# Gated layer combining short convolution, chunked band attention and memory attention

A Trainium2 kernel in Tile, and a series of changes to it. Each change is traced through the code, then its result is given.

The kernel normalises `x`, transposes it, and keeps it in SBUF as the pair `h_hi` and `h_lo`; every large product is the sum of three matmuls over such high and low parts. `unit` streams one 512-column weight slab in steps of `KB` row blocks through `load_w`, accumulates each output in a PSUM tile of tag `mm`, and hands it to an `evac` function. Two head groups of `band`, then the memory heads, run `attend`: scores, a softmax with its maximum, a transpose and the value product. Work that should trail a unit is queued in `later`, counted down once per `products` call and emptied by `flush`. Tags in the pools give each tile its slot, and the tracked reads and writes of tiles order the engines.

## The reference

~~~python
import jax, jax.numpy as jnp
from jax import lax
import numpy as np
D_MODEL = 2048
BATCH = 1
SEQ = 512
DEPTH = 1
CHUNK = 64
N_PREV = 8
N_BAND = N_PREV + 1
MEM_LEN = 256
HEAD_DIM = 128
W_A = 512
CONV_WIDTH = 3
H_B = 8
W_B = H_B * HEAD_DIM
H_M = 4
W_M = H_M * HEAD_DIM
N_BRANCH = 3
MAX_REL = 256
EPS = 1e-6
SPLIT_SIZES = (W_A, W_A, W_A, W_A,
               W_B, W_B, W_B, W_B,
               W_M, W_M,
               D_MODEL, D_MODEL, D_MODEL)
N_IN = sum(SPLIT_SIZES)
kernel_name = "hybrid_gated_conv_chunkattn_memory"
def rms_norm(x, g):
    xf = x.astype(jnp.float32)
    y = xf * lax.rsqrt(jnp.mean(xf * xf, axis=-1, keepdims=True) + EPS)
    return (y * g.astype(jnp.float32)).astype(x.dtype)
def short_conv_mixer(b, c, xin, conv_w):
    u = c * xin
    s = u.shape[1]
    up = jnp.pad(u, ((0, 0), (CONV_WIDTH - 1, 0), (0, 0)))
    y = up[:, 0:s] * conv_w[0]
    for tap in range(1, CONV_WIDTH):
        y = y + up[:, tap:tap + s] * conv_w[tap]
    return b * y
def relative_bias(rel_table):
    j = jnp.arange(N_BAND, dtype=jnp.int32)[:, None, None]
    iq = jnp.arange(CHUNK, dtype=jnp.int32)[None, :, None]
    ik = jnp.arange(CHUNK, dtype=jnp.int32)[None, None, :]
    rel = (N_PREV - j) * CHUNK + iq - ik
    idx = jnp.clip(rel, -MAX_REL, MAX_REL) + MAX_REL
    bias = rel_table[idx]
    return jnp.transpose(bias, (3, 1, 0, 2))[:, None]
def chunk_band_attention(q, k, v, q_g, k_g, rel_table):
    bsz, s, h, dh = q.shape
    nc = s // CHUNK
    q = rms_norm(q, q_g) * (dh ** -0.5)
    k = rms_norm(k, k_g)
    qc = q.reshape(bsz, nc, CHUNK, h, dh)
    pad = ((0, 0), (N_PREV, 0), (0, 0), (0, 0), (0, 0))
    kp = jnp.pad(k.reshape(bsz, nc, CHUNK, h, dh), pad)
    vp = jnp.pad(v.reshape(bsz, nc, CHUNK, h, dh), pad)
    scores = jnp.stack([jnp.einsum('bnqhd,bnkhd->bhnqk', qc, kp[:, j:j + nc])
                        for j in range(N_BAND)], axis=4).astype(jnp.float32)
    scores = scores + relative_bias(rel_table).astype(jnp.float32)
    valid = (jnp.arange(nc)[:, None] - N_PREV + jnp.arange(N_BAND)[None, :]) >= 0
    scores = jnp.where(valid.reshape(1, 1, nc, 1, N_BAND, 1), scores, -1e30)
    p = jax.nn.softmax(scores.reshape(bsz, h, nc, CHUNK, N_BAND * CHUNK), axis=-1)
    p = p.reshape(bsz, h, nc, CHUNK, N_BAND, CHUNK).astype(v.dtype)
    out = jnp.einsum('bhnqk,bnkhd->bnqhd', p[:, :, :, :, 0], vp[:, 0:nc])
    for j in range(1, N_BAND):
        out = out + jnp.einsum('bhnqk,bnkhd->bnqhd', p[:, :, :, :, j], vp[:, j:j + nc])
    return out.reshape(bsz, s, h * dh)
def memory_attention(q, mk, mv, q_g, k_g):
    bsz, s, h, dh = q.shape
    q = rms_norm(q, q_g) * (dh ** -0.5)
    mk = rms_norm(mk, k_g)
    sc = jnp.einsum('bshd,bmhd->bhsm', q, mk).astype(jnp.float32)
    p = jax.nn.softmax(sc, axis=-1).astype(mv.dtype)
    return jnp.einsum('bhsm,bmhd->bshd', p, mv).reshape(bsz, s, h * dh)
def setup_inputs(seed: int = 0) -> dict:
    key = jax.random.key(seed)
    ks = jax.random.split(key, 20)
    f32 = jnp.float32
    nrm = lambda k, shape, scale: jax.random.normal(k, shape, f32) * scale
    return {
        "x": nrm(ks[0], (BATCH, SEQ, D_MODEL), 1.0),
        "mem": nrm(ks[1], (BATCH, MEM_LEN, D_MODEL), 1.0),
        "norm_g": 1.0 + nrm(ks[2], (DEPTH, D_MODEL), 0.02),
        "w_in": nrm(ks[3], (DEPTH, D_MODEL, N_IN), D_MODEL ** -0.5),
        "b_gate": nrm(ks[4], (DEPTH, N_BRANCH, D_MODEL), 0.02),
        "conv_w": nrm(ks[5], (DEPTH, CONV_WIDTH, W_A), CONV_WIDTH ** -0.5),
        "q_norm_g": 1.0 + nrm(ks[6], (DEPTH, HEAD_DIM), 0.02),
        "k_norm_g": 1.0 + nrm(ks[7], (DEPTH, HEAD_DIM), 0.02),
        "rel_table": nrm(ks[8], (DEPTH, 2 * MAX_REL + 1, H_B), 0.5),
        "mem_norm_g": 1.0 + nrm(ks[9], (DEPTH, D_MODEL), 0.02),
        "w_mem_kv": nrm(ks[10], (DEPTH, D_MODEL, 2 * W_M), D_MODEL ** -0.5),
        "mq_norm_g": 1.0 + nrm(ks[11], (DEPTH, HEAD_DIM), 0.02),
        "mk_norm_g": 1.0 + nrm(ks[12], (DEPTH, HEAD_DIM), 0.02),
        "w_branch_a": nrm(ks[13], (DEPTH, W_A, D_MODEL), W_A ** -0.5),
        "w_branch_b": nrm(ks[14], (DEPTH, W_B, D_MODEL), W_B ** -0.5),
        "w_branch_m": nrm(ks[15], (DEPTH, W_M, D_MODEL), W_M ** -0.5),
        "w_out": nrm(ks[16], (DEPTH, D_MODEL, D_MODEL), (2.0 * DEPTH * D_MODEL) ** -0.5),
    }
def reference(x, mem, norm_g, w_in, b_gate, conv_w, q_norm_g, k_norm_g, rel_table,
              mem_norm_g, w_mem_kv, mq_norm_g, mk_norm_g, w_branch_a, w_branch_b,
              w_branch_m, w_out):
    bsz, s, _ = x.shape
    offsets = np.cumsum(SPLIT_SIZES)[:-1].tolist()
    for l in range(DEPTH):
        h = rms_norm(x, norm_g[l])
        proj = h @ w_in[l]
        (a_b, a_c, a_x, a_z, q, k, v, b_z, mq, m_z,
         g_a, g_b, g_m) = jnp.split(proj, offsets, axis=-1)
        ya = short_conv_mixer(a_b, a_c, a_x, conv_w[l]) * jax.nn.silu(a_z)
        ya = ya @ w_branch_a[l]
        yb = chunk_band_attention(q.reshape(bsz, s, H_B, HEAD_DIM),
                                  k.reshape(bsz, s, H_B, HEAD_DIM),
                                  v.reshape(bsz, s, H_B, HEAD_DIM),
                                  q_norm_g[l], k_norm_g[l], rel_table[l])
        yb = (yb * jax.nn.silu(b_z)) @ w_branch_b[l]
        mkv = rms_norm(mem, mem_norm_g[l]) @ w_mem_kv[l]
        mk, mv = jnp.split(mkv, 2, axis=-1)
        ym = memory_attention(mq.reshape(bsz, s, H_M, HEAD_DIM),
                              mk.reshape(bsz, MEM_LEN, H_M, HEAD_DIM),
                              mv.reshape(bsz, MEM_LEN, H_M, HEAD_DIM),
                              mq_norm_g[l], mk_norm_g[l])
        ym = (ym * jax.nn.silu(m_z)) @ w_branch_m[l]
        merged = (jax.nn.sigmoid(g_a + b_gate[l, 0]) * ya
                  + jax.nn.sigmoid(g_b + b_gate[l, 1]) * yb
                  + jax.nn.sigmoid(g_m + b_gate[l, 2]) * ym)
        x = x + merged @ w_out[l]
    return x
_drawn_inputs = setup_inputs
def setup_inputs(seed=0):
    import zlib
    import numpy as np
    out = dict(_drawn_inputs(seed))
    spreads = {}
    factors = {'norm_g': 5.846,
     'b_gate': 8.0,
     'q_norm_g': 64.0,
     'k_norm_g': 64.0,
     'rel_table': 35.968,
     'mem_norm_g': 64.0,
     'mq_norm_g': 64.0,
     'mk_norm_g': 64.0}
    for name, (base, spread) in spreads.items():
        noise = np.random.default_rng([zlib.crc32(name.encode()), seed]).standard_normal(out[name].shape)
        drawn = base * np.exp(spread * noise) if base else spread * noise
        out[name] = __import__('jax').numpy.asarray(drawn.astype(out[name].dtype))
    for name, factor in factors.items():
        out[name] = (out[name] * factor).astype(out[name].dtype)
    return out
~~~

## The kernel

This version passes the check below.

~~~python
from contextlib import ExitStack
import numpy as np
import concourse.bass as bass
import concourse.tile as tile
from concourse import mybir
from concourse.masks import make_identity
from concourse._compat import with_exitstack
F32 = mybir.dt.float32
F32R = mybir.dt.float32r
BF16 = mybir.dt.bfloat16
AF = mybir.ActivationFunctionType
ALU = mybir.AluOpType
AX = mybir.AxisListType
PSUM = bass.MemoryType.PSUM
P = 128
D = 2048
S = 512
MEM = 256
NK = D // P
NT = S // P
NMT = MEM // P
DH = 128
HB = 8
HM = 4
KB = 2
EPS = 1e-6
NEG = -1.0e30
ZLEN = 639
A_B, A_C, A_X, A_Z = 0, 512, 1024, 1536
C_Q, C_K, C_V, C_BZ = 2048, 3072, 4096, 5120
C_MQ, C_MZ = 6144, 6656
G_A, G_B, G_M = 7168, 9216, 11264
@with_exitstack
def trunk_layer(ctx: ExitStack, tc, x, mem, gx, gm, w_in, w_kv, bg, cw, hg, relz, w_a, w_b, w_m, w_o, out):
    nc = tc.nc
    cst = ctx.enter_context(tc.tile_pool(name="cst", bufs=1))
    big = ctx.enter_context(tc.tile_pool(name="big", bufs=1))
    wst = ctx.enter_context(tc.tile_pool(name="wst", bufs=2))
    tmp = ctx.enter_context(tc.tile_pool(name="tmp", bufs=2))
    sml = ctx.enter_context(tc.tile_pool(name="sml", bufs=4))
    ps_mm = ctx.enter_context(tc.tile_pool(name="ps_mm", bufs=4, space=PSUM))
    ps_at = ctx.enter_context(tc.tile_pool(name="ps_at", bufs=1, space=PSUM))
    dram = ctx.enter_context(tc.tile_pool(name="dram", bufs=2, space=bass.MemoryType.DRAM))
    ident = cst.tile([P, P], F32, name="ident")
    make_identity(nc, ident)
    mhalf = cst.tile([P, 8], F32, name="mhalf")
    nc.vector.memset(mhalf, -0.5)
    gm_sb = cst.tile([P, NK], F32, name="gm_sb")
    gx_sb = cst.tile([P, NK], F32, name="gx_sb")
    bg_sb = cst.tile([P, 3, NK], F32, name="bg_sb")
    cw_sb = cst.tile([P, 3, 4], F32, name="cw_sb")
    hg_sb = cst.tile([P, 4], F32, name="hg_sb")
    def unit_tile(i, name, dtype=F32):
        return big.tile([P, 4, S], dtype, tag=f"u{i}", name=name)
    def rstd_of(ss, n, scale, name):
        v = sml.tile([P, n], F32, tag="rv", name=f"v_{name}")
        nc.vector.tensor_scalar(v, ss, scale, EPS, ALU.mult, ALU.add)
        r = sml.tile([P, n], F32, tag="rr", name=f"r_{name}")
        nc.gpsimd.tensor_tensor(r, v, mhalf[:, :n], op=ALU.pow)
        t = sml.tile([P, n], F32, tag="rt", name=f"t_{name}")
        nc.vector.tensor_mul(t, r, r)
        nc.vector.tensor_mul(t, t, v)
        nc.vector.tensor_scalar(t, t, -0.5, 1.5, ALU.mult, ALU.add)
        nc.vector.tensor_mul(r, r, t)
        return r
    def norm_load(src, t, u, name):
        xt = big.tile([P, 4, S], F32, tag=f"u{u}", name=f"{name}{t}")
        for j in range(4):
            nc.sync.dma_start(xt[:, j, :], src[t * P:(t + 1) * P, j * S:(j + 1) * S])
        return xt
    def norm_tile(xt, t, g_sb, put, name):
        ss4 = sml.tile([P, 4], F32, tag="ss4", name=f"ss4_{name}{t}")
        for j in range(4):
            junk = tmp.tile([P, S], BF16, tag="sq", name=f"junk_{name}{t}_{j}", bufs=1)
            nc.scalar.activation(junk, xt[:, j, :], AF.Square, accum_out=ss4[:, j:j + 1])
        ss = sml.tile([P, 1], F32, tag="ss", name=f"ss_{name}{t}")
        nc.vector.tensor_reduce(ss, ss4, axis=AX.X, op=ALU.add)
        r = rstd_of(ss, 1, 1.0 / D, f"{name}{t}")
        for k4 in range(4):
            nc.vector.tensor_scalar_mul(xt[:, k4, :], xt[:, k4, :], r)
            pt = ps_at.tile([P, S], F32, tag="Q", name=f"pt_{name}{t}_{k4}")
            for j in range(4):
                nc.tensor.transpose(pt[:, j * P:(j + 1) * P], xt[:, k4, j * P:(j + 1) * P], ident)
            hs = tmp.tile([P, 4, P], F32, tag="hs", name=f"hs_{name}{t}_{k4}", bufs=4)
            nc.vector.tensor_tensor(
                hs, pt.rearrange("p (j c) -> p j c", j=4),
                g_sb[:, 4 * k4:4 * k4 + 4].unsqueeze(2).broadcast_to([P, 4, P]), op=ALU.mult)
            hi, lo = put(k4, t)
            nc.scalar.copy(hi, hs)
            nc.gpsimd.tensor_tensor(lo, hs, hi.bitcast(F32), op=ALU.subtract)
    def load_w(slab, k0, name, dst=None):
        raw = wst.tile([P, KB, 512], F32, tag="raw", name=f"raw_{name}_{k0}", bufs=3)
        nc.sync.dma_start(raw, slab[k0 * P:(k0 + KB) * P, :].rearrange("(k p) n -> p k n", p=P))
        if dst is None:
            hi = wst.tile([P, KB, 512], F32R, tag="whi", name=f"whi_{name}_{k0}")
            lo = wst.tile([P, KB, 512], F32R, tag="wlo", name=f"wlo_{name}_{k0}")
        else:
            hi, lo = dst[:, 0:KB, :], dst[:, KB:2 * KB, :]
        nc.scalar.copy(hi, raw)
        nc.vector.tensor_tensor(lo, raw, hi.bitcast(F32), op=ALU.subtract)
        return hi, lo
    later = []
    def tick():
        for e in later:
            e[0] -= 1
        while later and later[0][0] <= 0:
            later.pop(0)[1]()
    def flush():
        while later:
            later.pop(0)[1]()
    prev = [None]
    order = mybir.DependencyInfo(mybir.DependencyClass.NoSync, mybir.DependencyReason.DATA)
    def products(ps, c, k0, nk, w, act, chan):
        whi, wlo = w
        cs = slice(c * P, (c + 1) * P)
        for kk in range(KB):
            k = k0 + kk
            ahi, alo = act(k)
            if chan:
                ops = ((whi[:, kk, cs], ahi), (whi[:, kk, cs], alo), (wlo[:, kk, cs], ahi))
            else:
                ops = ((ahi[:, cs], whi[:, kk, :]), (ahi[:, cs], wlo[:, kk, :]), (alo[:, cs], whi[:, kk, :]))
            for i, (l, r) in enumerate(ops):
                ins = nc.tensor.matmul(ps, l, r, start=(k == 0 and i == 0), stop=(k == nk - 1 and i == 2))
                if i == 0 and kk == 0 and prev[0] is not None:
                    tc.add_manual_dep(ins.ins, prev[0], order, reason="products in order")
        prev[0] = ins.ins.name
        tick()
    def unit(name, slab, nk, act, evac, chan=True, nc_out=4):
        pss = [None] * nc_out
        for k0 in range(0, nk, KB):
            w = load_w(slab, k0, name)
            for c in range(nc_out):
                if k0 == 0:
                    pss[c] = ps_mm.tile([P, S], F32, tag="mm", name=f"ps_{name}_{c}")
                products(pss[c], c, k0, nk, w, act, chan)
                if k0 + KB == nk:
                    evac(c, pss[c])
    def qk_evac(name, gcol, dst):
        def evac(c, ps):
            raw = tmp.tile([P, 4, DH], F32, tag="hs", name=f"raw_{name}{c}", bufs=4)
            nc.scalar.copy(raw, ps.rearrange("p (h d) -> p h d", h=4))
            sq = tmp.tile([P, 4, DH], F32, tag="sq", name=f"sq_{name}{c}", bufs=1)
            nc.gpsimd.tensor_tensor(sq, raw, raw, op=ALU.mult)
            ss = sml.tile([P, 4], F32, tag="ss4", name=f"ss_{name}{c}")
            nc.vector.tensor_reduce(ss, sq, axis=AX.X, op=ALU.add)
            r = rstd_of(ss, 4, 1.0 / DH, f"{name}{c}")
            nc.vector.tensor_tensor(raw, raw, r.unsqueeze(2).broadcast_to([P, 4, DH]), op=ALU.mult)
            def turn():
                pt = ps_at.tile([P, 4, P], F32, tag="Q", name=f"pq_{name}{c}")
                for h in range(4):
                    nc.tensor.transpose(pt[:, h, :], raw[:, h, :], ident)
                nc.scalar.mul(dst[:, :, c * P:(c + 1) * P], pt, gcol)
            later.append([6, turn])
        return evac
    def split_to(hi, lo, f):
        nc.scalar.copy(hi, f)
        nc.gpsimd.tensor_tensor(lo, f, hi.bitcast(F32), op=ALU.subtract)
    def silu_evac(name, dst):
        def evac(c, ps):
            sg = tmp.tile([P, S], F32, tag="sig", name=f"sl_{name}{c}", bufs=4)
            nc.scalar.activation(sg, ps, AF.Sigmoid)
            nc.vector.tensor_mul(dst[:, c, :], ps, sg)
        return evac
    def attend(name, qT, kT, v_of, nkeys, bias, gate, yhi, ylo):
        po = ps_at.tile([P, S], F32, tag="O", name=f"po_{name}")
        for t in range(NT):
            n = nkeys(t)
            psc = ps_at.tile([P, S], F32, tag="S", name=f"psc_{name}_{t}")
            nc.tensor.matmul(psc[:, :n], qT[:, t * P:(t + 1) * P], kT[:, :n], start=True, stop=True)
            p = tmp.tile([P, S], F32, tag="p", name=f"p_{name}_{t}")
            nm = sml.tile([P, 1], F32, tag="nm", name=f"nm_{name}_{t}")
            rs = sml.tile([P, 1], F32, tag="rs", name=f"rs_{name}_{t}")
            if bias is not None:
                nc.vector.tensor_tensor_reduce(p[:, :n], psc[:, :n], bias[:, S - n:], -1.0, 3.0e38, ALU.add, ALU.min, nm)
                nc.scalar.activation(p[:, :n], p[:, :n], AF.Exp, bias=nm, scale=-1.0, accum_out=rs)
            else:
                nc.vector.tensor_reduce(nm, psc[:, :n], axis=AX.X, op=ALU.max, negate=True)
                nc.scalar.activation(p[:, :n], psc[:, :n], AF.Exp, bias=nm, accum_out=rs)
            ri = sml.tile([P, 1], F32, tag="ri", name=f"ri_{name}_{t}")
            nc.vector.reciprocal(ri, rs)
            nc.vector.tensor_scalar_mul(p[:, :n], p[:, :n], ri)
            ptp = ps_at.tile([P, S], F32, tag="T", name=f"ptp_{name}_{t}")
            for kt in range(n // P):
                nc.tensor.transpose(ptp[:, kt * P:(kt + 1) * P], p[:, kt * P:(kt + 1) * P], ident)
            pT = tmp.tile([P, S], F32, tag="pT", name=f"pT_{name}_{t}")
            nc.scalar.copy(pT[:, :n], ptp[:, :n])
            for kt in range(n // P):
                nc.tensor.matmul(po[:, t * P:(t + 1) * P], v_of(kt), pT[:, kt * P:(kt + 1) * P],
                                 start=(kt == 0), stop=(kt == n // P - 1))
        yf = tmp.tile([P, S], F32, tag="yf", name=f"yf_{name}")
        nc.vector.tensor_mul(yf, po, gate)
        split_to(yhi, ylo, yf)
    nc.sync.dma_start(gx_sb, gx)
    h_hi = big.tile([P, NK, S], F32R, tag="hh", name="h_hi")
    h_lo = big.tile([P, NK, S], F32R, tag="hl", name="h_lo")
    def put_h(k4, t):
        ts = slice(t * P, (t + 1) * P)
        return h_hi[:, 4 * k4:4 * k4 + 4, ts], h_lo[:, 4 * k4:4 * k4 + 4, ts]
    def hT(k):
        return h_hi[:, k, :], h_lo[:, k, :]
    def slab(c0):
        return w_in[:, c0:c0 + 512]
    xts = [norm_load(x, 0, 6, "x")]
    norm_tile(xts[0], 0, gx_sb, put_h, "x")
    w0 = []
    for i in range(NK // KB):
        dst = None if i < 2 else unit_tile(i - 2, f"w0_{i}", F32R)
        w0.append(load_w(slab(C_V), i * KB, "v0", dst))
        if i in (2, 4, 6):
            t = i // 2
            xts.append(norm_load(x, t, (6, 7, 8, 6)[t], "x"))
            if t == 1:
                nc.sync.dma_start(gm_sb, gm)
                nc.sync.dma_start(hg_sb, hg)
                nc.sync.dma_start(bg_sb, bg)
                nc.sync.dma_start(cw_sb, cw)
    qg = cst.tile([P, 4], F32, name="qg")
    nc.vector.tensor_scalar_mul(qg, hg_sb, float(DH) ** -0.5)
    v_sb = [unit_tile(9, "v0"), None]
    for t in range(NT):
        ps = ps_mm.tile([P, S], F32, tag="mm", name=f"ps_v0_{t}")
        for i in range(NK // KB):
            products(ps, t, i * KB, NK, w0[i], hT, False)
            if i == 0 and t + 1 < NT:
                norm_tile(xts[t + 1], t + 1, gx_sb, put_h, "x")
        nc.scalar.copy(v_sb[0][:, t, :], ps)
    yb = []
    def band(g, uq, uk, uz, uh, ul, uv=None):
        if uv is not None:
            v_sb[g] = unit_tile(uv, f"v{g}")
            unit(f"v{g}", slab(C_V + 512 * g), NK, hT, lambda c, ps: nc.scalar.copy(v_sb[g][:, c, :], ps), chan=False)
        q_sb = unit_tile(uq, f"q{g}")
        unit(f"q{g}", slab(C_Q + 512 * g), NK, hT, qk_evac(f"q{g}", qg[:, 0:1], q_sb), chan=False)
        k_sb = unit_tile(uk, f"k{g}")
        unit(f"k{g}", slab(C_K + 512 * g), NK, hT, qk_evac(f"k{g}", hg_sb[:, 1:2], k_sb), chan=False)
        sbz = unit_tile(uz, f"sbz{g}")
        unit(f"bz{g}", slab(C_BZ + 512 * g), NK, hT, silu_evac(f"bz{g}", sbz))
        flush()
        yh, yl = unit_tile(uh, f"yb_hi{g}", F32R), unit_tile(ul, f"yb_lo{g}", F32R)
        yb.append((yh, yl))
        for j in range(4):
            h = 4 * g + j
            bias = tmp.tile([P, S], F32, tag="bias", name=f"bias{h}")
            skew = dram.tile([P, ZLEN], F32, tag="skew", name=f"skew{h}")
            nc.sync.dma_start(skew, relz[h:h + 1, :].broadcast_to([P, ZLEN]))
            nc.sync.dma_start(bias, bass.AP(tensor=skew.tensor, offset=skew.offset + 127, ap=[[ZLEN - 1, P], [1, S]]))
            nc.vector.memset(bias[0:64, S - 64:], NEG)
            attend(f"b{h}", q_sb[:, j, :], k_sb[:, j, :], lambda kt, j=j: v_sb[g][:, kt, j * DH:(j + 1) * DH],
                   lambda t: (t + 1) * P, bias, sbz[:, j, :], yh[:, j, :], yl[:, j, :])
    band(0, 0, 1, 2, 3, 4)
    band(1, 6, 7, 8, 0, 1, uv=5)
    mq = unit_tile(10, "mq")
    unit("mq", slab(C_MQ), NK, hT, qk_evac("mq", qg[:, 2:3], mq), chan=False)
    def put_mem(k4, t):
        i, j = k4 // 2, (k4 % 2) * 4
        ts = slice(t * P, (t + 1) * P)
        return mT[i][:, j:j + 4, ts], mT[2 + i][:, j:j + 4, ts]
    def memT(k):
        return mT[k // 8][:, k % 8, :], mT[2 + k // 8][:, k % 8, :]
    mts = [norm_load(mem, 0, 9, "mem")]
    mT = [unit_tile(5 + i, f"memT{i}", F32R).rearrange("p a (b m) -> p (a b) m", m=MEM) for i in range(4)]
    def mem_norm(t):
        norm_tile(mts[t], t, gm_sb, put_mem, "mem")
        if t + 1 < NMT:
            mts.append(norm_load(mem, t + 1, 9, "mem"))
    later.append([8, lambda: mem_norm(0)])
    later.append([16, lambda: mem_norm(1)])
    smz = unit_tile(2, "smz")
    unit("mz", slab(C_MZ), NK, hT, silu_evac("mz", smz))
    flush()
    mkv = unit_tile(9, "mkv")
    mkT = mkv[:, 0:2, :].rearrange("p a (b m) -> p (a b) m", m=MEM)
    mv = mkv[:, 2:4, :]
    unit("mk", w_kv[:, 0:512], NK, memT, qk_evac("mk", hg_sb[:, 3:4], mkT), chan=False, nc_out=NMT)
    unit("mv", w_kv[:, 512:1024], NK, memT, lambda c, ps: nc.scalar.copy(mv[:, c, :], ps), chan=False, nc_out=NMT)
    flush()
    ym_hi, ym_lo = unit_tile(5, "ym_hi", F32R), unit_tile(6, "ym_lo", F32R)
    for h in range(HM):
        attend(f"m{h}", mq[:, h, :], mkT[:, h, :], lambda kt, h=h: mv[:, kt, h * DH:(h + 1) * DH],
               lambda t: MEM, None, smz[:, h, :], ym_hi[:, h, :], ym_lo[:, h, :])
    mg = [None] * 4
    def gate_and_branch(br, gi, gc, wbr, nk, act, first, fin):
        sigs = [None] * 4
        def gate_evac(c, ps):
            sigs[c] = tmp.tile([P, S], F32, tag="sig", name=f"sg_{br}_{gi}_{c}", bufs=4)
            j = 4 * gi + c
            bi = "abm".index(br)
            nc.scalar.activation(sigs[c], ps, AF.Sigmoid, bias=bg_sb[:, bi, j:j + 1])
        def branch_evac(c, ps):
            if first:
                nc.vector.tensor_mul(mg[gi][:, c, :], ps, sigs[c])
                return
            nc.vector.tensor_mul(sigs[c], ps, sigs[c])
            nc.gpsimd.tensor_tensor(mg[gi][:, c, :], mg[gi][:, c, :], sigs[c], op=ALU.add)
            if fin is not None:
                split_to(fin[0][:, c, :], fin[1][:, c, :], mg[gi][:, c, :])
        unit(f"g{br}{gi}", slab(gc + 512 * gi), NK, hT, gate_evac)
        unit(f"w{br}{gi}", wbr[:, 512 * gi:512 * (gi + 1)], nk, act, branch_evac)
    def act_b(k):
        return yb[k // 4][0][:, k % 4, :], yb[k // 4][1][:, k % 4, :]
    for gi in range(4):
        mg[gi] = unit_tile((7, 8, 9, 10)[gi], f"mg{gi}")
        gate_and_branch("b", gi, G_B, w_b, HB, act_b, True, None)
    saz = unit_tile(0, "saz")
    unit("az", slab(A_Z), NK, hT, silu_evac("az", saz))
    u_sb = unit_tile(1, "u_sb")
    unit("ac", slab(A_C), NK, hT, lambda c, ps: nc.scalar.copy(u_sb[:, c, :], ps))
    def conv_evac(c, ps):
        u = u_sb[:, c, :]
        nc.vector.tensor_mul(u, ps, u)
        y = tmp.tile([P, S], F32, tag="yf", name=f"cv{c}")
        nc.vector.tensor_scalar_mul(y, u, cw_sb[:, 2, c:c + 1])
        nc.vector.scalar_tensor_tensor(y[:, 1:], u[:, :S - 1], cw_sb[:, 1, c:c + 1], y[:, 1:], ALU.mult, ALU.add)
        nc.vector.scalar_tensor_tensor(y[:, 2:], u[:, :S - 2], cw_sb[:, 0, c:c + 1], y[:, 2:], ALU.mult, ALU.add)
        nc.gpsimd.tensor_tensor(saz[:, c, :], saz[:, c, :], y, op=ALU.mult)
    unit("ax", slab(A_X), NK, hT, conv_evac)
    ya_hi, ya_lo = unit_tile(3, "ya_hi", F32R), unit_tile(4, "ya_lo", F32R)
    def ab_evac(c, ps):
        y = tmp.tile([P, S], F32, tag="yf", name=f"ya{c}")
        nc.vector.tensor_mul(y, ps, saz[:, c, :])
        split_to(ya_hi[:, c, :], ya_lo[:, c, :], y)
    unit("ab", slab(A_B), NK, hT, ab_evac)
    for gi in range(4):
        gate_and_branch("a", gi, G_A, w_a, 4, lambda k: (ya_hi[:, k, :], ya_lo[:, k, :]), False, None)
    mh = []
    for gi in range(4):
        a, b = ((0, 1), (2, 3), (4, 7), (8, 9))[gi]
        mh.append((unit_tile(a, f"mh{gi}", F32R), unit_tile(b, f"ml{gi}", F32R)))
        gate_and_branch("m", gi, G_M, w_m, HM, lambda k: (ym_hi[:, k, :], ym_lo[:, k, :]), False, mh[gi])
    def act_o(k):
        return mh[k // 4][0][:, k % 4, :], mh[k // 4][1][:, k % 4, :]
    for n in range(4):
        ns = slice(512 * n, 512 * (n + 1))
        xr = unit_tile((6, 10)[n % 2], f"xr{n}")
        nc.sync.dma_start(xr, x[:, ns].rearrange("(t p) n -> p t n", p=P))
        def o_evac(c, ps, ns=ns, xr=xr):
            nc.vector.tensor_add(xr[:, c, :], xr[:, c, :], ps)
            nc.sync.dma_start(out[c * P:(c + 1) * P, ns], xr[:, c, :])
        unit(f"o{n}", w_o[:, ns], NK, act_o, o_evac, chan=False)
_cache = {}
def kernel(x, mem, norm_g, w_in, b_gate, conv_w, q_norm_g, k_norm_g, rel_table,
           mem_norm_g, w_mem_kv, mq_norm_g, mk_norm_g, w_branch_a, w_branch_b, w_branch_m, w_out):
    import concourse.bacc as bacc
    from concourse.bass_utils import run_bass_kernel_spmd as run
    def cols(v, n):
        return np.ascontiguousarray(np.asarray(v).reshape(n, P).T)
    rev = np.asarray(rel_table)[0, ::-1, :].T
    relz = np.concatenate([np.repeat(rev[:, :1], 255, axis=1), rev[:, :384]], axis=1)
    ins = {
        "x": np.asarray(x)[0],
        "mem": np.asarray(mem)[0],
        "gx": cols(norm_g, NK),
        "gm": cols(mem_norm_g, NK),
        "w_in": np.asarray(w_in)[0],
        "w_kv": np.asarray(w_mem_kv)[0],
        "bg": np.asarray(b_gate)[0].reshape(3, NK, P).transpose(2, 0, 1),
        "cw": np.asarray(conv_w)[0].reshape(3, 4, P).transpose(2, 0, 1),
        "hg": np.stack([np.asarray(g)[0] for g in (q_norm_g, k_norm_g, mq_norm_g, mk_norm_g)], axis=1),
        "relz": relz,
        "w_a": np.asarray(w_branch_a)[0],
        "w_b": np.asarray(w_branch_b)[0],
        "w_m": np.asarray(w_branch_m)[0],
        "w_o": np.asarray(w_out)[0],
    }
    nc = bacc.Bacc("TRN2", target_bir_lowering=False, num_devices=1, dynamic_dma_scratch_size=2048)
    arrays, args = {}, []
    for name, a in ins.items():
        a = np.ascontiguousarray(a)
        arrays[f"in_{name}"] = a
        args.append(nc.dram_tensor(f"in_{name}", a.shape, mybir.dt.from_np(a.dtype), kind="ExternalInput").ap())
    args.append(nc.dram_tensor("out_y", (S, D), F32, kind="ExternalOutput").ap())
    with tile.TileContext(nc) as tc:
        trunk_layer(tc, *args)
    r = run(nc, [arrays], core_ids=[0])
    return r.results[0]["out_y"].reshape(1, S, D)
~~~

## The check

Each version is built for the chip and then run in the instruction-level simulator with its race detector on. The run must end, and the outputs must be finite and agree with the reference within bounds. A version can fail by a data race (a PSUM bank conflict among them), a semaphore race, a deadlock, NaN or inf, wrong values, a read of memory that it has not written, or a refusal by the build. The simulator fills memory that was never written with NaN and refuses most reads of bytes that still belong to an earlier tile. Tile gives a tile its slot at its first write; tiles of one tag take their slots in the order in which the code first writes them, while other ready work may be reordered; a deadlock over slots is found when the kernel is built.

## Change 1, to the kernel above

~~~diff
--- before.py
+++ after.py
@@ -37,7 +37,7 @@
     big = ctx.enter_context(tc.tile_pool(name="big", bufs=1))
     wst = ctx.enter_context(tc.tile_pool(name="wst", bufs=2))
     tmp = ctx.enter_context(tc.tile_pool(name="tmp", bufs=2))
-    sml = ctx.enter_context(tc.tile_pool(name="sml", bufs=4))
+    sml = ctx.enter_context(tc.tile_pool(name="sml", bufs=3))
     ps_mm = ctx.enter_context(tc.tile_pool(name="ps_mm", bufs=4, space=PSUM))
     ps_at = ctx.enter_context(tc.tile_pool(name="ps_at", bufs=1, space=PSUM))
     dram = ctx.enter_context(tc.tile_pool(name="dram", bufs=2, space=bass.MemoryType.DRAM))
@@ -151,7 +151,7 @@
                 for h in range(4):
                     nc.tensor.transpose(pt[:, h, :], raw[:, h, :], ident)
                 nc.scalar.mul(dst[:, :, c * P:(c + 1) * P], pt, gcol)
-            later.append([6, turn])
+            later.append([8 + 4 * c, turn])
         return evac
     def split_to(hi, lo, f):
         nc.scalar.copy(hi, f)
@@ -317,7 +317,7 @@
     unit("ax", slab(A_X), NK, hT, conv_evac)
     ya_hi, ya_lo = unit_tile(3, "ya_hi", F32R), unit_tile(4, "ya_lo", F32R)
     def ab_evac(c, ps):
-        y = tmp.tile([P, S], F32, tag="yf", name=f"ya{c}")
+        y = tmp.tile([P, S], F32, tag="sig", name=f"ya{c}", bufs=4)
         nc.vector.tensor_mul(y, ps, saz[:, c, :])
         split_to(ya_hi[:, c, :], ya_lo[:, c, :], y)
     unit("ab", slab(A_B), NK, hT, ab_evac)
~~~

It cuts the `sml` pool to three slots per tag, delays each `turn` in `qk_evac` by `8 + 4 * c` ticks, and moves `ab_evac`'s `y` to tag `sig`. Two things are to be checked: whether every queued `turn` reads its `raw` before a later tile needs that `hs` slot, and whether three `sml` slots cover all statistics alive at once.

`qk_evac` appends `[8 + 4 * c, turn]`, and every `products` call ticks once. When a four-output unit ends, the counters stand at 5, 10, 15 and 20. The next unit makes 32 calls and reaches its first `evac` at call 29, so all four `turn` calls, whose transposes are the last readers of `raw`, are traced before another `raw` is asked for. In `mz` both `mem_norm` entries sit behind the last `turn` and start at call 20, so their `hs` tiles follow it. After `mk` the counters are 7 and 12, inside the 16 calls of `mv`. Each of the four `hs` slots is freed by earlier code.

`rstd_of` takes one `rv`, `rr` and `rt`, and `r` is last read by a multiply in the same evacuation or `norm_tile`. `turn` reads `raw`, `ident`, its own `pt` and `gcol`, a `cst` column, and no `sml` tile. `attend` needs one `nm`, `rs` and `ri` per `t`. Tiles of `ss4` and `ss` are last read by the reduction in `norm_tile` or by `rstd_of`. One live tile per tag meets three slots.

`ab_evac` asks `sig` with `bufs=4`, as `silu_evac` and `gate_evac` do, and `split_to` reads `y` at once.

Verdict: it passes the check.

Result: the version passed the check.

## Change 2, on top of change 1

~~~diff
--- before.py
+++ after.py
@@ -92,8 +92,8 @@
         raw = wst.tile([P, KB, 512], F32, tag="raw", name=f"raw_{name}_{k0}", bufs=3)
         nc.sync.dma_start(raw, slab[k0 * P:(k0 + KB) * P, :].rearrange("(k p) n -> p k n", p=P))
         if dst is None:
-            hi = wst.tile([P, KB, 512], F32R, tag="whi", name=f"whi_{name}_{k0}")
-            lo = wst.tile([P, KB, 512], F32R, tag="wlo", name=f"wlo_{name}_{k0}")
+            hi = wst.tile([P, KB, 512], F32R, tag="whi", name=f"whi_{name}_{k0}", bufs=3)
+            lo = wst.tile([P, KB, 512], F32R, tag="wlo", name=f"wlo_{name}_{k0}", bufs=3)
         else:
             hi, lo = dst[:, 0:KB, :], dst[:, KB:2 * KB, :]
         nc.scalar.copy(hi, raw)
@@ -188,7 +188,7 @@
             for kt in range(n // P):
                 nc.tensor.matmul(po[:, t * P:(t + 1) * P], v_of(kt), pT[:, kt * P:(kt + 1) * P],
                                  start=(kt == 0), stop=(kt == n // P - 1))
-        yf = tmp.tile([P, S], F32, tag="yf", name=f"yf_{name}")
+        yf = tmp.tile([P, S], F32, tag="yf", name=f"yf_{name}", bufs=1)
         nc.vector.tensor_mul(yf, po, gate)
         split_to(yhi, ylo, yf)
     nc.sync.dma_start(gx_sb, gx)
@@ -202,29 +202,77 @@
     def slab(c0):
         return w_in[:, c0:c0 + 512]
     xts = [norm_load(x, 0, 6, "x")]
-    norm_tile(xts[0], 0, gx_sb, put_h, "x")
+    early = slice((NT - 1) * P, NT * P)
+    xg = unit_tile(10, "xg")
+    ss4 = sml.tile([P, 4], F32, tag="ss4", name="ss4_x0")
+    for k4 in range(4):
+        ks = slice(4 * k4, 4 * k4 + 4)
+        pt = ps_at.tile([P, 4, P], F32, tag="STOQ"[k4], name=f"pt_x0_{k4}")
+        for j in range(4):
+            nc.tensor.transpose(pt[:, j, :], xts[0][:, k4, j * P:(j + 1) * P], ident)
+        xk = xg[:, k4, :].rearrange("p (j c) -> p j c", j=4)
+        nc.vector.tensor_tensor(xk, pt, gx_sb[:, ks].unsqueeze(2).broadcast_to([P, 4, P]), op=ALU.mult)
+        nc.scalar.copy(h_hi[:, ks, early], xk)
+        nc.vector.tensor_tensor(h_lo[:, ks, early], xk, h_hi[:, ks, early].bitcast(F32), op=ALU.subtract)
     w0 = []
-    for i in range(NK // KB):
-        dst = None if i < 2 else unit_tile(i - 2, f"w0_{i}", F32R)
-        w0.append(load_w(slab(C_V), i * KB, "v0", dst))
-        if i in (2, 4, 6):
-            t = i // 2
-            xts.append(norm_load(x, t, (6, 7, 8, 6)[t], "x"))
-            if t == 1:
-                nc.sync.dma_start(gm_sb, gm)
-                nc.sync.dma_start(hg_sb, hg)
-                nc.sync.dma_start(bg_sb, bg)
-                nc.sync.dma_start(cw_sb, cw)
+    def load0(i):
+        w0.append(load_w(slab(C_V), i * KB, "v0", None if i < 2 else unit_tile(i - 2, f"w0_{i}", F32R)))
+    def hT0(k):
+        return h_hi[:, k, early], h_lo[:, k, early]
+    v_sb = [unit_tile(9, "v0"), None]
+    pss = [None] * NT
+    def run0(t, i):
+        if i == 0:
+            pss[t] = ps_mm.tile([P, S], F32, tag="mm", name=f"ps_v0_{t}")
+        products(pss[t], 0 if t == 0 else t, i * KB, NK, w0[i], hT if t else hT0, False)
+    for i in range(3):
+        load0(i)
+        run0(0, i)
+    for j in range(4):
+        junk = tmp.tile([P, S], BF16, tag="sq", name=f"junk_x0_{j}", bufs=1)
+        nc.scalar.activation(junk, xts[0][:, j, :], AF.Square, accum_out=ss4[:, j:j + 1])
+    xts.append(norm_load(x, 1, 7, "x"))
+    norm_tile(xts[1], 1, gx_sb, put_h, "x")
+    for i in range(3, 5):
+        load0(i)
+        run0(0, i)
+    ss0 = sml.tile([P, 1], F32, tag="ss", name="ss_x0")
+    nc.vector.tensor_reduce(ss0, ss4, axis=AX.X, op=ALU.add)
+    r0 = cst.tile([P, 1], F32, name="r0")
+    nc.vector.tensor_copy(r0, rstd_of(ss0, 1, 1.0 / D, "x0"))
+    xts.append(norm_load(x, 2, 8, "x"))
+    norm_tile(xts[2], 2, gx_sb, put_h, "x")
+    for i in range(5):
+        run0(1, i)
+    for i in range(5, 8):
+        load0(i)
+        run0(0, i)
+    nc.scalar.mul(v_sb[0][:, 0, :], pss[0], r0)
+    for i in range(5, 8):
+        run0(1, i)
+    nc.scalar.copy(v_sb[0][:, 1, :], pss[1])
+    xts.append(norm_load(x, 3, 6, "x"))
+    norm_tile(xts[3], 3, gx_sb, put_h, "x")
+    nc.sync.dma_start(gm_sb, gm)
+    nc.sync.dma_start(hg_sb, hg)
+    nc.sync.dma_start(bg_sb, bg)
+    nc.sync.dma_start(cw_sb, cw)
+    for t in (2, 3):
+        for i in range(8):
+            run0(t, i)
+        nc.scalar.copy(v_sb[0][:, t, :], pss[t])
     qg = cst.tile([P, 4], F32, name="qg")
     nc.vector.tensor_scalar_mul(qg, hg_sb, float(DH) ** -0.5)
-    v_sb = [unit_tile(9, "v0"), None]
-    for t in range(NT):
-        ps = ps_mm.tile([P, S], F32, tag="mm", name=f"ps_v0_{t}")
-        for i in range(NK // KB):
-            products(ps, t, i * KB, NK, w0[i], hT, False)
-            if i == 0 and t + 1 < NT:
-                norm_tile(xts[t + 1], t + 1, gx_sb, put_h, "x")
-        nc.scalar.copy(v_sb[0][:, t, :], ps)
+    rb = tmp.tile([P, P], F32, tag="sq", name="rb", bufs=1)
+    nc.vector.tensor_scalar(rb, ident, 0.0, r0, ALU.mult, ALU.add)
+    rrow = ps_at.tile([P, P], F32, tag="S", name="rrow")
+    nc.tensor.matmul(rrow, rb, ident, start=True, stop=True)
+    for k4 in range(4):
+        xk = xg[:, k4, :].rearrange("p (j c) -> p j c", j=4)
+        nc.vector.tensor_tensor(xk, xk, rrow.unsqueeze(1).broadcast_to([P, 4, P]), op=ALU.mult)
+        hi, lo = put_h(k4, 0)
+        nc.scalar.copy(hi, xk)
+        nc.gpsimd.tensor_tensor(lo, xk, hi.bitcast(F32), op=ALU.subtract)
     yb = []
     def band(g, uq, uk, uz, uh, ul, uv=None):
         if uv is not None:
@@ -264,8 +312,8 @@
         norm_tile(mts[t], t, gm_sb, put_mem, "mem")
         if t + 1 < NMT:
             mts.append(norm_load(mem, t + 1, 9, "mem"))
-    later.append([8, lambda: mem_norm(0)])
-    later.append([16, lambda: mem_norm(1)])
+    later.append([22, lambda: mem_norm(0)])
+    later.append([27, lambda: mem_norm(1)])
     smz = unit_tile(2, "smz")
     unit("mz", slab(C_MZ), NK, hT, silu_evac("mz", smz))
     flush()
~~~

It starts the first value projection on unnormalised x columns parked in `early`, rescales by `r0`, deepens `whi` and `wlo` to three slots, gives attention's `yf` `bufs=1`, and delays `mem_norm`. Two things are to be checked: whether all tile-0 products read the `early` columns before `norm_tile` for tile 3 overwrites them, and whether every `yf` request agrees on a slot count that fits SBUF.

`early` is columns 384 to 511, and `run0(0, i)` reads them through `hT0`. Its eight calls stand at i = 0–2, 3–4 and 5–7, all above `norm_tile(xts[3], 3, gx_sb, put_h, "x")`, whose `put_h(k4, 3)` names the same columns. Tiles 1 and 2 write columns 128 to 383 only. Dependencies follow code order, so the copy into `h_hi` and the subtraction into `h_lo` wait for all tile-0 matmuls. This place holds.

`attend` now requests `yf` with `bufs=1`, and runs twelve times: eight band heads and four memory heads. `conv_evac` still says `y = tmp.tile([P, S], F32, tag="yf", name=f"cv{c}")`, without `bufs`, so it takes the default of `tmp`, which is 2. `ab_evac` uses `sig` and has no part in this.

All tiles of a tag share one set of slots. When `unit("ax", slab(A_X), NK, hT, conv_evac)` evacuates c = 0, its `tile` call asks two slots of a tag already fixed at one. No byte on the chip is endangered; the pool simply has two sizes for one tag, and the build stops at that request.

Verdict: the build refuses it.

Result: the version was refused by the build.

~~~text
AssertionError: In a pool, same tags must have the same bufs, align_bytes and offset, but bufs 2 != 1 or align_bytes 32 != 32 or offset None != None for yf
  line 422, in kernel: trunk_layer(tc, *args)
  line 365, in trunk_layer: unit("ax", slab(A_X), NK, hT, conv_evac)
  line 138, in unit: evac(c, pss[c])
  line 360, in conv_evac: y = tmp.tile([P, S], F32, tag="yf", name=f"cv{c}")
~~~

## Change 3, on top of change 1

~~~diff
--- before.py
+++ after.py
@@ -92,8 +92,8 @@
         raw = wst.tile([P, KB, 512], F32, tag="raw", name=f"raw_{name}_{k0}", bufs=3)
         nc.sync.dma_start(raw, slab[k0 * P:(k0 + KB) * P, :].rearrange("(k p) n -> p k n", p=P))
         if dst is None:
-            hi = wst.tile([P, KB, 512], F32R, tag="whi", name=f"whi_{name}_{k0}")
-            lo = wst.tile([P, KB, 512], F32R, tag="wlo", name=f"wlo_{name}_{k0}")
+            hi = wst.tile([P, KB, 512], F32R, tag="whi", name=f"whi_{name}_{k0}", bufs=3)
+            lo = wst.tile([P, KB, 512], F32R, tag="wlo", name=f"wlo_{name}_{k0}", bufs=3)
         else:
             hi, lo = dst[:, 0:KB, :], dst[:, KB:2 * KB, :]
         nc.scalar.copy(hi, raw)
@@ -188,7 +188,7 @@
             for kt in range(n // P):
                 nc.tensor.matmul(po[:, t * P:(t + 1) * P], v_of(kt), pT[:, kt * P:(kt + 1) * P],
                                  start=(kt == 0), stop=(kt == n // P - 1))
-        yf = tmp.tile([P, S], F32, tag="yf", name=f"yf_{name}")
+        yf = tmp.tile([P, S], F32, tag="yf", name=f"yf_{name}", bufs=1)
         nc.vector.tensor_mul(yf, po, gate)
         split_to(yhi, ylo, yf)
     nc.sync.dma_start(gx_sb, gx)
@@ -202,29 +202,77 @@
     def slab(c0):
         return w_in[:, c0:c0 + 512]
     xts = [norm_load(x, 0, 6, "x")]
-    norm_tile(xts[0], 0, gx_sb, put_h, "x")
+    early = slice((NT - 1) * P, NT * P)
+    xg = unit_tile(10, "xg")
+    ss4 = sml.tile([P, 4], F32, tag="ss4", name="ss4_x0")
+    for k4 in range(4):
+        ks = slice(4 * k4, 4 * k4 + 4)
+        pt = ps_at.tile([P, 4, P], F32, tag="STOQ"[k4], name=f"pt_x0_{k4}")
+        for j in range(4):
+            nc.tensor.transpose(pt[:, j, :], xts[0][:, k4, j * P:(j + 1) * P], ident)
+        xk = xg[:, k4, :].rearrange("p (j c) -> p j c", j=4)
+        nc.vector.tensor_tensor(xk, pt, gx_sb[:, ks].unsqueeze(2).broadcast_to([P, 4, P]), op=ALU.mult)
+        nc.scalar.copy(h_hi[:, ks, early], xk)
+        nc.vector.tensor_tensor(h_lo[:, ks, early], xk, h_hi[:, ks, early].bitcast(F32), op=ALU.subtract)
     w0 = []
-    for i in range(NK // KB):
-        dst = None if i < 2 else unit_tile(i - 2, f"w0_{i}", F32R)
-        w0.append(load_w(slab(C_V), i * KB, "v0", dst))
-        if i in (2, 4, 6):
-            t = i // 2
-            xts.append(norm_load(x, t, (6, 7, 8, 6)[t], "x"))
-            if t == 1:
-                nc.sync.dma_start(gm_sb, gm)
-                nc.sync.dma_start(hg_sb, hg)
-                nc.sync.dma_start(bg_sb, bg)
-                nc.sync.dma_start(cw_sb, cw)
+    def load0(i):
+        w0.append(load_w(slab(C_V), i * KB, "v0", None if i < 2 else unit_tile(i - 2, f"w0_{i}", F32R)))
+    def hT0(k):
+        return h_hi[:, k, early], h_lo[:, k, early]
+    v_sb = [unit_tile(9, "v0"), None]
+    pss = [None] * NT
+    def run0(t, i):
+        if i == 0:
+            pss[t] = ps_mm.tile([P, S], F32, tag="mm", name=f"ps_v0_{t}")
+        products(pss[t], 0 if t == 0 else t, i * KB, NK, w0[i], hT if t else hT0, False)
+    for i in range(3):
+        load0(i)
+        run0(0, i)
+    for j in range(4):
+        junk = tmp.tile([P, S], BF16, tag="sq", name=f"junk_x0_{j}", bufs=1)
+        nc.scalar.activation(junk, xts[0][:, j, :], AF.Square, accum_out=ss4[:, j:j + 1])
+    xts.append(norm_load(x, 1, 7, "x"))
+    norm_tile(xts[1], 1, gx_sb, put_h, "x")
+    for i in range(3, 5):
+        load0(i)
+        run0(0, i)
+    ss0 = sml.tile([P, 1], F32, tag="ss", name="ss_x0")
+    nc.vector.tensor_reduce(ss0, ss4, axis=AX.X, op=ALU.add)
+    r0 = cst.tile([P, 1], F32, name="r0")
+    nc.vector.tensor_copy(r0, rstd_of(ss0, 1, 1.0 / D, "x0"))
+    xts.append(norm_load(x, 2, 8, "x"))
+    norm_tile(xts[2], 2, gx_sb, put_h, "x")
+    for i in range(5):
+        run0(1, i)
+    for i in range(5, 8):
+        load0(i)
+        run0(0, i)
+    nc.scalar.mul(v_sb[0][:, 0, :], pss[0], r0)
+    for i in range(5, 8):
+        run0(1, i)
+    nc.scalar.copy(v_sb[0][:, 1, :], pss[1])
+    xts.append(norm_load(x, 3, 6, "x"))
+    norm_tile(xts[3], 3, gx_sb, put_h, "x")
+    nc.sync.dma_start(gm_sb, gm)
+    nc.sync.dma_start(hg_sb, hg)
+    nc.sync.dma_start(bg_sb, bg)
+    nc.sync.dma_start(cw_sb, cw)
+    for t in (2, 3):
+        for i in range(8):
+            run0(t, i)
+        nc.scalar.copy(v_sb[0][:, t, :], pss[t])
     qg = cst.tile([P, 4], F32, name="qg")
     nc.vector.tensor_scalar_mul(qg, hg_sb, float(DH) ** -0.5)
-    v_sb = [unit_tile(9, "v0"), None]
-    for t in range(NT):
-        ps = ps_mm.tile([P, S], F32, tag="mm", name=f"ps_v0_{t}")
-        for i in range(NK // KB):
-            products(ps, t, i * KB, NK, w0[i], hT, False)
-            if i == 0 and t + 1 < NT:
-                norm_tile(xts[t + 1], t + 1, gx_sb, put_h, "x")
-        nc.scalar.copy(v_sb[0][:, t, :], ps)
+    rb = tmp.tile([P, P], F32, tag="sq", name="rb", bufs=1)
+    nc.vector.tensor_scalar(rb, ident, 0.0, r0, ALU.mult, ALU.add)
+    rrow = ps_at.tile([P, P], F32, tag="S", name="rrow")
+    nc.tensor.matmul(rrow, rb, ident, start=True, stop=True)
+    for k4 in range(4):
+        xk = xg[:, k4, :].rearrange("p (j c) -> p j c", j=4)
+        nc.vector.tensor_tensor(xk, xk, rrow.unsqueeze(1).broadcast_to([P, 4, P]), op=ALU.mult)
+        hi, lo = put_h(k4, 0)
+        nc.scalar.copy(hi, xk)
+        nc.gpsimd.tensor_tensor(lo, xk, hi.bitcast(F32), op=ALU.subtract)
     yb = []
     def band(g, uq, uk, uz, uh, ul, uv=None):
         if uv is not None:
@@ -264,8 +312,8 @@
         norm_tile(mts[t], t, gm_sb, put_mem, "mem")
         if t + 1 < NMT:
             mts.append(norm_load(mem, t + 1, 9, "mem"))
-    later.append([8, lambda: mem_norm(0)])
-    later.append([16, lambda: mem_norm(1)])
+    later.append([22, lambda: mem_norm(0)])
+    later.append([27, lambda: mem_norm(1)])
     smz = unit_tile(2, "smz")
     unit("mz", slab(C_MZ), NK, hT, silu_evac("mz", smz))
     flush()
@@ -309,7 +357,7 @@
     def conv_evac(c, ps):
         u = u_sb[:, c, :]
         nc.vector.tensor_mul(u, ps, u)
-        y = tmp.tile([P, S], F32, tag="yf", name=f"cv{c}")
+        y = tmp.tile([P, S], F32, tag="sig", name=f"cv{c}", bufs=4)
         nc.vector.tensor_scalar_mul(y, u, cw_sb[:, 2, c:c + 1])
         nc.vector.scalar_tensor_tensor(y[:, 1:], u[:, :S - 1], cw_sb[:, 1, c:c + 1], y[:, 1:], ALU.mult, ALU.add)
         nc.vector.scalar_tensor_tensor(y[:, 2:], u[:, :S - 2], cw_sb[:, 0, c:c + 1], y[:, 2:], ALU.mult, ALU.add)
@@ -317,7 +365,7 @@
     unit("ax", slab(A_X), NK, hT, conv_evac)
     ya_hi, ya_lo = unit_tile(3, "ya_hi", F32R), unit_tile(4, "ya_lo", F32R)
     def ab_evac(c, ps):
-        y = tmp.tile([P, S], F32, tag="sig", name=f"ya{c}", bufs=4)
+        y = tmp.tile([P, S], F32, tag="yf", name=f"ya{c}")
         nc.vector.tensor_mul(y, ps, saz[:, c, :])
         split_to(ya_hi[:, c, :], ya_lo[:, c, :], y)
     unit("ab", slab(A_B), NK, hT, ab_evac)
~~~

It starts the first value projection on unnormalised x columns, rescales by `r0`, deepens `whi`/`wlo`, delays `mem_norm`, sets attention's `yf` to `bufs=1`, and swaps the tags of `conv_evac`'s and `ab_evac`'s `y`. Two things are to be checked: whether the `yf` requests in `attend` and `ab_evac` agree on a slot count that fits SBUF, and whether `rrow` carries each token's `r0` along its free dimension.

`attend` requests `yf` with `bufs=1` for eight band heads and four memory heads, all traced before the convolution branch. `conv_evac` has moved to `sig` with `bufs=4`, the count that `silu_evac` and `gate_evac` give. `ab_evac` has moved back: `y = tmp.tile([P, S], F32, tag="yf", name=f"ya{c}")` names no `bufs`, and `tmp` was opened with `bufs=2`.

One tag owns one set of slots, so `yf` is fixed at one by the first head. `unit("ab", slab(A_B), NK, hT, ab_evac)` calls its evacuation for c = 0 in the eighth weight step, and that `tile` call asks for two. Whether the bytes fit is not reached, because no single count exists to size the tag by. The chip would suffer no hazard; the pool refuses the request.

`rb` is `ident` times 0 plus `r0`, so row p holds `r0[p]` in all 128 columns. The matmul forms `rb` transposed times `ident`, and element (m, n) is `r0[n]`. Every partition of `rrow` thus carries the token scales along its free dimension, as `xk` needs. That part is right, but the build ends at `ya0`.

Verdict: the build refuses it.

Result: the version was refused by the build.

~~~text
AssertionError: In a pool, same tags must have the same bufs, align_bytes and offset, but bufs 2 != 1 or align_bytes 32 != 32 or offset None != None for yf
  line 422, in kernel: trunk_layer(tc, *args)
  line 371, in trunk_layer: unit("ab", slab(A_B), NK, hT, ab_evac)
  line 138, in unit: evac(c, pss[c])
  line 368, in ab_evac: y = tmp.tile([P, S], F32, tag="yf", name=f"ya{c}")
~~~

## Change 4, on top of change 1

~~~diff
--- before.py
+++ after.py
@@ -92,8 +92,8 @@
         raw = wst.tile([P, KB, 512], F32, tag="raw", name=f"raw_{name}_{k0}", bufs=3)
         nc.sync.dma_start(raw, slab[k0 * P:(k0 + KB) * P, :].rearrange("(k p) n -> p k n", p=P))
         if dst is None:
-            hi = wst.tile([P, KB, 512], F32R, tag="whi", name=f"whi_{name}_{k0}")
-            lo = wst.tile([P, KB, 512], F32R, tag="wlo", name=f"wlo_{name}_{k0}")
+            hi = wst.tile([P, KB, 512], F32R, tag="whi", name=f"whi_{name}_{k0}", bufs=3)
+            lo = wst.tile([P, KB, 512], F32R, tag="wlo", name=f"wlo_{name}_{k0}", bufs=3)
         else:
             hi, lo = dst[:, 0:KB, :], dst[:, KB:2 * KB, :]
         nc.scalar.copy(hi, raw)
@@ -188,7 +188,7 @@
             for kt in range(n // P):
                 nc.tensor.matmul(po[:, t * P:(t + 1) * P], v_of(kt), pT[:, kt * P:(kt + 1) * P],
                                  start=(kt == 0), stop=(kt == n // P - 1))
-        yf = tmp.tile([P, S], F32, tag="yf", name=f"yf_{name}")
+        yf = tmp.tile([P, S], F32, tag="yf", name=f"yf_{name}", bufs=1)
         nc.vector.tensor_mul(yf, po, gate)
         split_to(yhi, ylo, yf)
     nc.sync.dma_start(gx_sb, gx)
@@ -264,8 +264,8 @@
         norm_tile(mts[t], t, gm_sb, put_mem, "mem")
         if t + 1 < NMT:
             mts.append(norm_load(mem, t + 1, 9, "mem"))
-    later.append([8, lambda: mem_norm(0)])
-    later.append([16, lambda: mem_norm(1)])
+    later.append([22, lambda: mem_norm(0)])
+    later.append([27, lambda: mem_norm(1)])
     smz = unit_tile(2, "smz")
     unit("mz", slab(C_MZ), NK, hT, silu_evac("mz", smz))
     flush()
@@ -309,7 +309,7 @@
     def conv_evac(c, ps):
         u = u_sb[:, c, :]
         nc.vector.tensor_mul(u, ps, u)
-        y = tmp.tile([P, S], F32, tag="yf", name=f"cv{c}")
+        y = tmp.tile([P, S], F32, tag="yf", name=f"cv{c}", bufs=1)
         nc.vector.tensor_scalar_mul(y, u, cw_sb[:, 2, c:c + 1])
         nc.vector.scalar_tensor_tensor(y[:, 1:], u[:, :S - 1], cw_sb[:, 1, c:c + 1], y[:, 1:], ALU.mult, ALU.add)
         nc.vector.scalar_tensor_tensor(y[:, 2:], u[:, :S - 2], cw_sb[:, 0, c:c + 1], y[:, 2:], ALU.mult, ALU.add)
@@ -317,7 +317,7 @@
     unit("ax", slab(A_X), NK, hT, conv_evac)
     ya_hi, ya_lo = unit_tile(3, "ya_hi", F32R), unit_tile(4, "ya_lo", F32R)
     def ab_evac(c, ps):
-        y = tmp.tile([P, S], F32, tag="sig", name=f"ya{c}", bufs=4)
+        y = tmp.tile([P, S], F32, tag="yf", name=f"ya{c}", bufs=1)
         nc.vector.tensor_mul(y, ps, saz[:, c, :])
         split_to(ya_hi[:, c, :], ya_lo[:, c, :], y)
     unit("ab", slab(A_B), NK, hT, ab_evac)
~~~

It gives `whi` and `wlo` three slots, sets every `yf` request to `bufs=1`, returns `ab_evac`'s `y` to `yf`, and queues `mem_norm` at 22 and 27 ticks. Two things are to be checked: whether the enlarged weight slots fit in SBUF beside the other pools, and whether each `yf` tile's last reader can finish before the next tile's first write.

Per partition, `cst` holds 992 bytes in 32-byte units. `big` holds eleven unit tiles of 8192 and two of 32768, 155648 in all. `wst` now has nine slots of 4096, 36864. `tmp` holds `sq` 2048, `hs` and `sig` 8192 each, `p`, `pT` and `bias` 4096 each and `yf` 2048, 32768 in all. `sml` has eight tags of three 32-byte slots, 768. The sum is 227040. The Trainium skill, "SBUF — State Buffer", gives 224 KiB active less the descriptor scratch, here `dynamic_dma_scratch_size=2048`, which leaves 227328. The pools fit.

All three `yf` sites say `bufs=1`. In `attend` and `ab_evac` the readers are the two lines of `split_to`; in `conv_evac` the last reader is the GpSimd multiply into `saz`. Each is traced before the next `yf` tile and waits on nothing from it, so the slot is released and the next first write proceeds.

In `mz` the `turn` counters are 5, 10, 15 and 20, so `mem_norm` follows at calls 22 and 27 of 32, with the `hs` slots already freed.

Verdict: it passes the check.

Result: the version passed the check.

## Change 5, on top of change 4

~~~diff
--- before.py
+++ after.py
@@ -309,7 +309,7 @@
     def conv_evac(c, ps):
         u = u_sb[:, c, :]
         nc.vector.tensor_mul(u, ps, u)
-        y = tmp.tile([P, S], F32, tag="yf", name=f"cv{c}", bufs=1)
+        y = tmp.tile([P, S], F32, tag="sig", name=f"cv{c}", bufs=4)
         nc.vector.tensor_scalar_mul(y, u, cw_sb[:, 2, c:c + 1])
         nc.vector.scalar_tensor_tensor(y[:, 1:], u[:, :S - 1], cw_sb[:, 1, c:c + 1], y[:, 1:], ALU.mult, ALU.add)
         nc.vector.scalar_tensor_tensor(y[:, 2:], u[:, :S - 2], cw_sb[:, 0, c:c + 1], y[:, 2:], ALU.mult, ALU.add)
@@ -317,7 +317,7 @@
     unit("ax", slab(A_X), NK, hT, conv_evac)
     ya_hi, ya_lo = unit_tile(3, "ya_hi", F32R), unit_tile(4, "ya_lo", F32R)
     def ab_evac(c, ps):
-        y = tmp.tile([P, S], F32, tag="yf", name=f"ya{c}", bufs=1)
+        y = tmp.tile([P, S], F32, tag="sig", name=f"ya{c}", bufs=4)
         nc.vector.tensor_mul(y, ps, saz[:, c, :])
         split_to(ya_hi[:, c, :], ya_lo[:, c, :], y)
     unit("ab", slab(A_B), NK, hT, ab_evac)
~~~

It moves the `y` tiles of `conv_evac` and `ab_evac` from the single-slot tag `yf` to the four-slot tag `sig`. Two things are to be checked: whether the `sig` slots are released by their earlier sigmoid readers when these `y` tiles are first written, and whether each `y` is fully read before the `gate_evac` tiles reuse its slot.

Around the change the `sig` tiles come in the order `sl_az0` to `sl_az3`, `cv0` to `cv3`, `ya0` to `ya3`, then `sg_a_0_0` to `sg_a_0_3`. Each `sl_az` tile is read once, by `nc.vector.tensor_mul(dst[:, c, :], ps, sg)`, directly after its Sigmoid. The unit `ac` takes no `sig` tile, so all four readers stand before `cv0`, and none of them needs a `cv` tile. The slots are released, and `nc.vector.tensor_scalar_mul(y, u, cw_sb[:, 2, c:c + 1])` makes the first write. The last reader of each `cv` is the GpSimd multiply into `saz`, traced before `ya0`.

`ya` is read by the ScalarE copy and the GpSimd subtraction of `split_to`. They write `ya_hi` and `ya_lo` in units 3 and 4, whose former tiles were last read in the `wb3` unit, so they wait on no later gate tile. The Sigmoid of `gate_evac` writes a slot only after both reads. Four gate tiles then live until `branch_evac`, matching four slots.

Both requests say `bufs=4` at 2048 bytes, as all `sig` requests do, and `yf` is left to `attend` alone with one slot.

Verdict: it passes the check.

Result: the version passed the check.

## Change 6, to the kernel above

~~~diff
--- before.py
+++ after.py
@@ -260,15 +260,11 @@
         return mT[k // 8][:, k % 8, :], mT[2 + k // 8][:, k % 8, :]
     mts = [norm_load(mem, 0, 9, "mem")]
     mT = [unit_tile(5 + i, f"memT{i}", F32R).rearrange("p a (b m) -> p (a b) m", m=MEM) for i in range(4)]
-    def mem_norm(t):
-        norm_tile(mts[t], t, gm_sb, put_mem, "mem")
-        if t + 1 < NMT:
-            mts.append(norm_load(mem, t + 1, 9, "mem"))
-    later.append([8, lambda: mem_norm(0)])
-    later.append([16, lambda: mem_norm(1)])
+    norm_tile(mts[0], 0, gm_sb, put_mem, "mem")
+    mts.append(norm_load(mem, 1, 9, "mem"))
+    norm_tile(mts[1], 1, gm_sb, put_mem, "mem")
     smz = unit_tile(2, "smz")
     unit("mz", slab(C_MZ), NK, hT, silu_evac("mz", smz))
-    flush()
     mkv = unit_tile(9, "mkv")
     mkT = mkv[:, 0:2, :].rearrange("p a (b m) -> p (a b) m", m=MEM)
     mv = mkv[:, 2:4, :]
~~~

It runs both memory `norm_tile` calls directly before the `mz` unit instead of queueing them in `later`, and drops the `flush()` after that unit. Two things are to be checked: whether `norm_tile` can obtain `hs` and `Q` slots while the `mq` `turn` calls are still queued, and whether every `mq` `turn` is issued before `attend` reads `mq`.

`mq` ends with `raw_mq0` to `raw_mq3` in the four `hs` slots. Their last readers are the transposes inside `turn`, whose counters stand at 3, 4, 5 and 6, and nothing ticks before `mz`. The diff calls `norm_tile(mts[0], 0, gm_sb, put_mem, "mem")` ahead of `mz`, so in code order every `pt_mem` tile precedes `pq_mq0` on tag `Q`, which has one slot.

`pt_mem0_0` takes that slot. Its reader, the VectorE multiply by `g_sb`, must write `hs_mem0_0`, which needs an `hs` slot, and 4 of 4 are held. `raw_mq0` is freed only by the transposes that write `pq_mq0`. `pq_mq0` needs `Q`, held by `pt_mem0_0` until that multiply runs. The circle is closed, and reordering cannot open it, since tiles of one tag are first written in code order.

The `turn` calls leave the queue at calls 3 to 6 of the 32 in `mz`, so the dropped `flush()` would have found it empty, and `attend` still follows every `turn`. That place is harmless; scheduling stops on the circle of `hs` and `Q`.

Verdict: it deadlocks.

Result: the version deadlocked.

~~~text
DeadlockException: Deadlock detected!
Tile mem1_3735 (needed by I-3736, InstDMACopy from kernel.py::69) is waiting for a slot of tag 'u9' of pool 'big' (bufs=1); all of that tag's slots are held by mem0_3666.
Tile pt_mem0_1_3706 (needed by I-3707, InstMatmult from kernel.py::83) is waiting for a slot of tag 'Q' of pool 'ps_at' (bufs=1); all of that tag's slots are held by pt_mem0_0_3696.
Tile hs_mem0_0_3701 (needed by I-3702, InstTensorTensor from kernel.py::85) is waiting for a slot of tag 'hs' of pool 'tmp' (bufs=4); all of that tag's slots are held by raw_mq0_3584, raw_mq1_3606, raw_mq2_3628, raw_mq3_3650.
Tile whi_mk_4_4122 (needed by I-4124, InstTensorCopy from kernel.py::99) is waiting for a slot of tag 'whi' of pool 'wst' (bufs=2); all of that tag's slots are held by whi_mk_0_4084, whi_mk_2_4104.
[cut]
~~~

## Change 7, to the kernel above

~~~diff
--- before.py
+++ after.py
@@ -309,7 +309,7 @@
     def conv_evac(c, ps):
         u = u_sb[:, c, :]
         nc.vector.tensor_mul(u, ps, u)
-        y = tmp.tile([P, S], F32, tag="yf", name=f"cv{c}")
+        y = tmp.tile([P, S], F32, tag="sig", name=f"cv{c}", bufs=4)
         nc.vector.tensor_scalar_mul(y, u, cw_sb[:, 2, c:c + 1])
         nc.vector.scalar_tensor_tensor(y[:, 1:], u[:, :S - 1], cw_sb[:, 1, c:c + 1], y[:, 1:], ALU.mult, ALU.add)
         nc.vector.scalar_tensor_tensor(y[:, 2:], u[:, :S - 2], cw_sb[:, 0, c:c + 1], y[:, 2:], ALU.mult, ALU.add)
~~~

It moves the `y` tile in `conv_evac` from tag `yf` to the four-slot tag `sig`, leaving the `yf` requests in `attend` and `ab_evac` unchanged. Two things are to be checked: whether the `silu_evac` tiles of `az` have released their `sig` slots when `y` is first written, and whether the `saz` multiply reads `y` before `gate_evac` reuses its slot.

`silu_evac` for `az` writes four `sig` tiles, and each is read by one VectorE multiply into `saz`, on the line after its Sigmoid. The unit `ac` follows and requests no `sig` tile; only then does `ax` call `conv_evac`. When `cv0` is requested, all four readers are traced, and they depend only on `ps`, `sg` and unit 0. Their slots come free, and `nc.vector.tensor_scalar_mul(y, u, cw_sb[:, 2, c:c + 1])` is the first write of `y`. The request says `bufs=4`, like `silu_evac` and `gate_evac`, and the tile has the same 2048 bytes per partition.

Two `scalar_tensor_tensor` lines update `y`, and `nc.gpsimd.tensor_tensor(saz[:, c, :], saz[:, c, :], y, op=ALU.mult)` is its last reader. The next `sig` tile after `cv3` is `sg_a_0_0`, first written by the Sigmoid of `gate_evac`, after the whole `ab` unit in code. With four slots it needs one `cv` released, and a release depends on the GpSimd read, which waits on no later gate tile.

`attend` and `ab_evac` both leave `yf` at the default of two, so that tag keeps one count.

Verdict: it passes the check.

Result: the version passed the check.
